# A change to a kernel

A Trainium2 kernel in raw Bass. Each change is traced through the code before it is run; then its result is given, and at the end why.

## The inputs

From the reference program:

~~~python
D_MODEL = 1024
BATCH = 1
SEQ = 512
DEPTH = 1
HEAD_DIM = 64
N_HEADS = D_MODEL // HEAD_DIM
NSA_HEADS = N_HEADS // 2
SWA_HEADS = N_HEADS - NSA_HEADS
NSA_KV = 2
NSA_GROUP = NSA_HEADS // NSA_KV
SWA_KV = 2
SWA_GROUP = SWA_HEADS // SWA_KV
MIX_WIDTH = (NSA_HEADS + SWA_HEADS) * HEAD_DIM
SWA_WINDOW = 128
NSA_WINDOW = 512
CMP_LEN = 32
CMP_STRIDE = 16
CMP_HIDDEN = 256
SLC_BLOCK = 64
SLC_TOPK = 16
NSA_BRANCHES = 3
BAND_QBLOCK = 128
SLC_QCHUNK = 64
D_FF = 2816
CONV_WIDTH = 3
ROPE_THETA = 10000.0
RMS_EPS = 1e-6
NEG = -1e30
BIG = 1e9
IN_SIZES = [
    NSA_HEADS * HEAD_DIM,
    NSA_KV * HEAD_DIM, NSA_KV * HEAD_DIM,
    NSA_KV * HEAD_DIM, NSA_KV * HEAD_DIM,
    NSA_KV * HEAD_DIM, NSA_KV * HEAD_DIM,
    NSA_HEADS * NSA_BRANCHES,
    SWA_HEADS * HEAD_DIM,
    SWA_KV * HEAD_DIM, SWA_KV * HEAD_DIM,
]
IN_WIDTH = int(sum(IN_SIZES))
IN_SPLITS = [int(v) for v in np.cumsum(IN_SIZES)[:-1]]
DEPTH_2 = 2
BLOCK_Q = 128
EPS = 1e-6
NEG_INF = -1e30
def setup_inputs(seed=0):
    out = dict(first_inputs(seed))
    for name, value in second_inputs(seed + 1).items():
        if name != "x":
            out[name + "_2"] = value
    return out
def setup_inputs(seed=0):
    import zlib
    import numpy as np
    out = dict(_drawn_inputs(seed))
    spreads = {}
    factors = {'swa_sinks': 6.745,
     'conv_b': 2.997,
     'l0_mla_q_a_norm_2': 8.0,
     'l0_mla_kv_a_norm_2': 2.849,
     'l0_mla_q_norm_2': 8.0,
     'l0_mla_k_norm_2': 8.0,
     'l1_fox_q_norm_2': 4.805,
     'l1_fox_k_norm_2': 5.897}
    for name, (base, spread) in spreads.items():
        noise = np.random.default_rng([zlib.crc32(name.encode()), seed]).standard_normal(out[name].shape)
        drawn = base * np.exp(spread * noise) if base else spread * noise
        out[name] = __import__('jax').numpy.asarray(drawn.astype(out[name].dtype))
    for name, factor in factors.items():
        out[name] = (out[name] * factor).astype(out[name].dtype)
    return out
~~~

## The kernel

This version passes the check below. Parts that the changes do not touch are left out, as marked.

~~~python
from contextlib import ExitStack
import concourse.bass as bass
from concourse import mybir
P = 128
SEQ = 512
D = 1024
NT = SEQ // P
KD = D // P
DFF = 2816
KF = DFF // P
HD = 64
EPS = 1e-6
NEG = -1e30
W = 512
# ... lines 15 to 17 left out
MQK = 96
# ... lines 19 to 36 left out
        self.sem, self.n, self.base, self.before, self.newest = sem, 0, 0, 0, None
    def own(self):
        self.n += 1
        self.newest = (self.sem, self.base + self.n)
        return self.sem, 1
    def done(self, sem, value):
        self.newest = (sem, value)
        return sem, 1
# ... lines 45 to 47 left out
        self.before, self.n = self.n, 0
# ... lines 49 to 52 left out
def build(nc, A, out):
    top = ExitStack()
    sems = {}
    def sem(name):
        name = shared.get(name, (name, 0))[0]
        if name not in sems:
            sems[name] = top.enter_context(nc.semaphore(name))
        return sems[name]
# ... lines 61 to 86 left out
    def at(name, value):
        name, start = shared.get(name, (name, 0))
        return sem(name), value + start
    def sb(name, shape, dt=F32, ctx=top):
        return ctx.enter_context(nc.sbuf_tensor(name, shape, dt))
# ... lines 92 to 99 left out
    gains = sb("gains", [P, 2, D])
# ... lines 101 to 110 left out
    one = sb("one", [P, 1])
# ... lines 112 to 131 left out
    dump = sb("dump", [P, D], BF16)
    rg = var[:, 28:30]
    lay = ExitStack()
    xt_hi = sb("xt_hi", [P, KD, SEQ], F32R, lay)
    xt_lo = sb("xt_lo", [P, KD, SEQ], F32R, lay)
# ... lines 137 to 145 stand in the diff
    prob = sb("prob", [P, 4, SEQ], F32, lay)
    prob_t = sb("prob_t", [P, 2, SEQ], F32, lay)
    sb_ln = sb("sb_ln", [P, 4, SEQ], F32, lay)
    lay.close()
    lay = ExitStack()
    sb("before_cat", [P, 8 * SEQ], F32, lay)
    cat_e = sb("cat_e", [P, NT, 8 * CMP], F32, lay)
    cat_t = sb("cat_t", [P, NT, 8 * CMP], F32, lay)
    lay.close()
    lay = ExitStack()
# ... lines 156 to 165 left out
    o_ = ExitStack()
# ... lines 167 to 176 left out
    kct = sb("kct", [HD, 2, CMP], F32, u)
    vbd = sb("vbd", [P, 2, 4 * HD], F32, u)
    chid = sb("chid", [P, 2, 256], F32, u)
# ... lines 180 to 204 stand in the diff
    kf = sb("kf", [P, 8, SEQ], F32, u)
    v3 = sb("v3", [P, NT, D], F32, u)
    ck_t = sb("ck_t", [P, SEQ], BF16, u)
    pick8 = sb("pick8", [P, 8], F32, u)
    pick = sb("pick", [P, 8, P], BF16, u)
    o_ = ExitStack()
    tri = sb("tri", [P, P], F32, o_)
    ones = sb("ones", [P, P], F32, o_)
# ... lines 213 to 218 left out
    fox_rooms = dict(inv_t=sb("inv_t", [P, 2, SEQ], F32, u), o_sb=sb("o_sb", [P, 2, SEQ], F32, u),
                     inv_w=sb("inv_w", [P, 8, HD], F32, u), inv=sb("inv", [P, 8], F32, u))
    fox_rooms["p_turn"] = sb("p_turn", [P, 2, 2, 13, P], F32, u)
# ... lines 222 to 234 left out
    u.close()
    u_hold = sb("u_hold", [P, 2 * KF * SEQ], F32, lay)
    top.push(lay.pop_all())
# ... lines 238 to 244 stand in the diff
        return w.rearrange("(k p) c -> p k c", p=P)[:, kts, c0:c0 + n] if isinstance(c0, int) else \
            w.rearrange("(k p) c -> p k c", p=P)[:, kts, bass.ds(c0, n)]
    class Phase:
        def __init__(self, name, g0, groups):
# ... lines 249 to 256 stand in the diff
    for name, n in (("in1", 5), ("cmp", 2), ("out1", 2), ("up1", 11), ("down1", 6), ("in2", 5),
                    ("out2", 2), ("up2", 11), ("down2", 6), ("in3", 7), ("out3", 2), ("up3", 11), ("down3", 6)):
        phases[name] = Phase(name, g, n)
# ... lines 260 to 278 left out
    def sp_group(e, grp, slabs, stride=W):
        STRIDE[0] = stride
        for s, parts in enumerate(slabs):
            SLOT[0] = s
            sp_slab(e, 4 * grp + s, parts)
    def gain_load(e, n, wait=None):
        if wait:
            e.wait_ge(*wait)
        rows = GAINS[n]
        col = 0
        for r in rows:
            w = r.shape[-1]
            e.dma_start(gains[:, n % 2, col:col + w], r.partition_broadcast(P)).then_inc(
                sem(f"gain_full{n % 2}"), 32 // len(rows))
            col += w
# ... lines 294 to 296 left out
    def wait_apart(e, s, value):
        e.wait_ge(s, value)
# ... lines 299 to 301 left out
    def two_kt(w, c0, n):
        return [[(0, cols(w, c0, n, slice(2 * s, 2 * s + 2)))] for s in range(4)]
# ... lines 304 to 318 left out
    def _(e):
        ph = phases
        for t in range(NT):
            e.dma_start(h[:, t, :], A["x"][0, t * P:(t + 1) * P, :]).then_inc(sem(f"h_full{t}"), 16)
# ... lines 323 to 329 left out
        gain_load(e, 1, at("cmp_f", 2))
        gain_load(e, 2)
        with e.Fori(0, 2) as c:
            sp_group(e, c + ph["out1"].g0, two_kt(A["w_out"][0], c * W, W))
        gain_load(e, 3, at("n1_xn", NT))
        def mid1():
            gain_load(e, 4, at("out1_res", NT))
            gain_load(e, 5, at("n3_xn", NT))
# ... lines 338 to 351 stand in the diff
        with e.Fori(1, 6) as c:
            sp_group(e, c + (ph["in3"].g0 + 1), two_kt(A["l1_w_in_2"], c * W, W))
        gain_load(e, 8, at("n6_xn", NT))
        with e.Fori(0, 2) as c:
            sp_group(e, c + ph["out3"].g0, two_kt(A["l1_w_o_2"], c * W, W))
        sp_ffn(e, ph["up3"], ph["down3"], A["l1_w_gate_2"], A["l1_w_up_2"], 0, A["l1_w_down_2"], lambda: None)
# ... lines 358 to 361 left out
    def split_slab(e, grp, s, width):
# ... lines 363 to 367 left out
        e.tensor_scalar(w_hi[:, s, 0:width], r, 1.0, 0.0, ALU.mult, ALU.add).then_inc(split, 1)
        e.wait_ge(split, 2 * n + 1)
        e.tensor_tensor(w_lo[:, s, 0:width], r, w_hi[:, s, 0:width].bitcast(F32), ALU.subtract).then_inc(split, 1)
    def split_cols(e, grp, s, k, n):
# ... lines 372 to 377 left out
        e.tensor_scalar(view(w_hi[:, s, :]), view(raw[:, s % 2, :]), 1.0, 0.0, ALU.mult, ALU.add).then_inc(split, 1)
        e.wait_ge(split, 2 * m + 1)
        e.tensor_tensor(view(w_lo[:, s, :]), view(raw[:, s % 2, :]), view(w_hi[:, s, :].bitcast(F32)),
                        ALU.subtract).then_inc(split, 1)
# ... lines 382 to 390 left out
    def prob_at(g, x):
        n = (4 - g % 4) * P
        if x == 0:
            a = (0, 512, 896, 1152)[g % 4]
            return tok[:, a:a + n]
        if g % 2 == 0:
            a = (1280, None, 1792)[g % 4]
            return tok[:, a:a + n]
        a = (None, 0, None, 384)[g % 4]
        return scratch[:, :, :].rearrange("p a n -> p (a n)")[:, a:a + n]
# ... lines 401 to 407 left out
    class Pairs:
# ... lines 409 to 412 left out
        def is_soft(self, g):
            return g < 4 * self.soft
        def turn_round(self, g):
            return g + (2 if self.is_soft(g) else 3)
        def turned_in(self, r):
            return [g for g in (r - 2, r - 3) if 0 <= g < self.steps and self.turn_round(g) == r]
        def values_round(self, p):
            return 4 * p + (9 if p < self.soft else 10)
        def inverse_round(self, p):
            return self.turn_round(4 * p + 7) if p + 1 < self.pairs else 4 * p + 6
        def pair_in(self, r, of, pairs):
# ... lines 424 to 433 stand in the diff
        def widened(p):
            e.wait_ge(*at(f"{name}_r", p + 1))
            if p:
                e.wait_ge(*at(f"{name}_t", 4 * p + 4))
            e.tensor_copy(inv_w[:, :, :], inv[:, :].unsqueeze(2).broadcast_to([P, 8, HD])).then_inc(sem(f"{name}_iw"), 1)
        def halves(p):
            e.wait_ge(*at(f"{name}_x", p + 1))
            e.tensor_scalar(xt_hi[:, p, :], o_sb[:, p % 2, :], 1.0, 0.0, ALU.mult, ALU.add).then_inc(
                sem(f"{name}_hi"), 1)
# ... lines 443 to 455 stand in the diff
                    widened(p)
            if r in slabs:
                split_slab(e, *slabs[r], SLAB)
# ... lines 459 to 467 stand in the diff
        def one_head(hd, hh):
            e.tensor_copy(q_st[0:rows, hh, :], q_src(hd)).then_inc(sem(f"{ph}_q"), 1)
# ... lines 470 to 473 left out
        with e.Fori(1, iters) as j:
            for hh in range(2):
                e.wait_ge(*at(f"{ph}_qk", 8 * j + (4 * hh - 4)))
# ... lines 477 to 482 left out
    def _(e):
        consts = sem("consts")
        e.memset(ident[:, :], 0.0).then_inc(consts, 1)
        e.memset(one[:, :], 1.0).then_inc(consts, 1)
# ... lines 487 to 504 left out
        ph = phases
# ... lines 506 to 508 left out
        split_all(e, ph["cmp"])
        stage_queries(e, "nsa", lambda hd: heads(qt1, hd if isinstance(hd, int) else hd % 8), HD, 8,
                      [at("in1_tpa", 13), at("in1_tpd", 13), (slab_used, 4 * (ph["cmp"].g0 + 2)), at("cat_s", 1)])
        stage_queries(e, "swa", lambda hd: heads(qt1, hd + 8), HD, 4, [], ("nsa", 64))
        split_all(e, ph["out1"])
        split_all(e, ph["up1"])
        split_down(e, ph["down1"])
# ... lines 516 to 521 stand in the diff
        split_down(e, ph["down2"])
        for s in range(4):
            split_cols(e, ph["in3"].g0, s, 2, W)
# ... lines 525 to 533 left out
        for i, a in enumerate((8, 16, 64, 72, 80)):
            e.tensor_tensor(pick8[:, :], pick8[:, :] if i else ident[:, 0:8], ident[:, a:a + 8], ALU.add).then_inc(picks, 1)
            e.wait_ge(picks, i + 1)
        e.tensor_copy(pick[:, :, :], pick8[:, :].unsqueeze(2).broadcast_to([P, 8, P])).then_inc(picks, 1)
        pool_pairs(e, fox, {9 + 4 * s: (ph["out3"].g0, s) for s in range(4)})
        split_all(e, ph["out3"], 1)
# ... lines 540 to 546 stand in the diff
        alternate([(64 * i, HD, qt1[:, i, :]) for i in range(8)]),
        alternate([(0, HD, kt1[:, 0, :]), (64, HD, kt1[:, 1, :]), (128, HD, vct[:, 0, :]), (192, HD, vct[:, 1, :]),
                   (256, HD, kt1[:, 2, :]), (320, HD, kt1[:, 3, :])]),
# ... lines 550 to 553 left out
    def mla_heads(dst, h0, which):
        return alternate([(MQK * i, MQK, dst[:, h0 + i, :]) for i in range(4)], g_col[0:MQK, which:which + 1])
    T_IN2 = [
        [(0, P, (cq_hi[:, 0, :], cq_lo[:, 0, :]), "s"), (P, P, (cq_hi[:, 1, :], cq_lo[:, 1, :]), "s"),
         (QR, P, (ckv_hi[:, :], ckv_lo[:, :]), "s")],
        alternate([(P * i, P, qs[:, i, :]) for i in range(4)]),
        mla_heads(qm, 0, 0),
# ... lines 561 to 568 stand in the diff
    T_IN3.insert(1, [])
    FOX_CHUNKS = {0: 0, 2: 1, 3: 2, 4: 3}
    def t_plan(t_lists):
        plan, n = [], {"a": 0, "d": 0}
# ... lines 573 to 585 left out
    def pe_turn(e, name, plan, c, tok_waits):
# ... lines 587 to 597 left out
    def pe_project(e, name, chunks, plan, turns, tok_waits, xt, turn, hooks=None):
        g0 = phases[name].g0
# ... lines 600 to 620 left out
        def input_there(t):
            e.wait_ge(*at(f"{xt}_lo", 2 * t + 2))
# ... lines 623 to 637 left out
        for c in range(1, len(chunks)):
            for s in range(chunks[c][2]):
# ... lines 640 to 652 left out
                for x in turns.get((c, s), ()):
                    pe_turn(e, name, plan, x, tok_waits(x))
# ... lines 655 to 764 left out
    def pe_up(e, name, xt, turn):
        g0 = phases[name].g0
# ... lines 767 to 783 left out
        for T, tiles in ((slice(0, SEQ // 2), 2), (slice(SEQ // 2, SEQ), 4)):
            e.wait_ge(*at(f"{xt}_lo", 2 * tiles))
# ... lines 786 to 813 left out
    def is_turned(st, g, y):
        k = turner(st, g, y)
        n = sum(turner(st, gg, yy) == k for gg in range(g + 1) for yy in range(2) if (gg, yy) <= (g, y))
        return at(f"{st.name}_pt{k}", n)
    def turned_probs(st, g, y):
        i = 3 - g % 4
        return st.rooms["p_turn"][:, g // 4 % 2, :, i:4 * i + 1:3, y * HD:(y + 1) * HD].rearrange("p x b n -> p b x n")
    def turned_bank(g, y):
        return bank(4 + y, (4 - g % 4) * P).rearrange("p (b x n) -> p b x n", x=2, n=HD)
    def inverses_turned(st, p):
        return at(f"{st.name}_t", 4 * p + 8) if p < st.pairs - 1 else at(f"{st.name}_ri", 1)
    def turned_inverses(y):
# ... lines 826 to 832 stand in the diff
                e.wait_ge(*at(f"{name}_p", scores_free(g)))
            score(e, g // 4, 3 - g % 4, score_banks(g)).then_inc(sem(f"{name}_s"), 1)
        def turn_probs(g):
# ... lines 836 to 842 stand in the diff
            if g >= 8 and g % 4 == 0 and st.is_soft(g - 8):
                e.wait_ge(*at(f"{name}_ra", g // 4 - 1))
                e.wait_ge(*at(f"{name}_rd", g // 4 - 1))
            for kb in range(4 - g % 4):
                for x in range(2):
                    for y in range(2):
                        r = slice(y * HD, (y + 1) * HD)
# ... lines 850 to 854 left out
        def turn_inverses(p):
            e.wait_ge(*at(f"{name}_iw", p + 1))
            for i in range(NT):
                c = 2 * (3 - i)
                for y in range(2):
                    r = slice(y * HD, (y + 1) * HD)
                    m = e.transpose(turned_inverses(y)[:, i * HD:(i + 1) * HD],
                                    st.rooms["inv_w"][r, c:c + 2, :].rearrange("p c n -> p (c n)"), ident[r, r])
            return m
        def values(p):
            for g in (4 * p + 2, 4 * p + 3):
                for y in range(2):
# ... lines 867 to 872 stand in the diff
                                 st.rooms["p_turn"][:, p % 2, x, 4 * kb:3 * kb + 4, :].rearrange("p b n -> p (b n)"),
                                 start=kb == 0, stop=kb == 3)
            m.then_inc(sem(f"{name}_o"), 1)
# ... lines 876 to 881 stand in the diff
                for s, v in banks:
                    e.wait_ge(s, v)
# ... lines 884 to 887 left out
            if r == st.steps + 2 and st.soft == st.pairs:
                for y in range(2):
                    e.wait_ge(*is_turned(st, st.steps - 1, y))
# ... lines 891 to 901 left out
    def mix_scores(e, p, i, b):
# ... lines 903 to 973 left out
    att = {
        "nsa": dict(name="nsa", iters=8, look=3, dh=HD, band=False, mask=causal,
                    k=lambda hd: heads(kt1, hd // 4 + 2), v=lambda hd: columns(v1, hd // 4),
                    banks=[at("cat_fin", NT)]),
        "swa": dict(name="swa", iters=4, look=3, dh=HD, band=True, mask=causal,
                    k=lambda hd: heads(kt1, hd // 4 + 6), v=lambda hd: columns(v1, hd // 4 + 4),
                    banks=[at("nsa_ofree", 66)]),
    }
    @block.tensor
    def _(e):
# ... lines 984 to 1002 left out
        g0 = phases["cmp"].g0
# ... lines 1004 to 1056 left out
        def x_cq(k, t):
            return cq_hi[:, k, t * P:(t + 1) * P], cq_lo[:, k, t * P:(t + 1) * P]
        def x_ckv(k, t):
# ... lines 1060 to 1071 stand in the diff
        pe_down(e, "down2", "up2", turn("n7"), {1: (0,), 2: (1,)})
        g3 = phases["in3"].g0
        plan = t_plan(T_IN3)
# ... lines 1075 to 1128 left out
    def act_rstd(e, od, name, k, n, a=0, step=1):
# ... lines 1130 to 1133 left out
        e.activation(rstd[:, cs], sq_a[:, cs], ACT.Exp, scale=-0.5).then_inc(*od.done(*at(f"{name}_y", k)))
# ... lines 1135 to 1139 left out
    def act_high(e, od, name, t):
        for i in (2 * t, 2 * t + 1):
            q = i % 2
            e.wait_ge(*at(f"{name}_tp", i + 1))
            e.activation(xt_hi[:, 4 * q:4 * q + 4, t * P:(t + 1) * P],
                         bank(turn_bank(name, i)).rearrange("p (k s) -> p k s", k=4), ACT.Copy).then_inc(
# ... lines 1146 to 1188 left out
    def act_turned(e, od, name, plan, c):
        for i, (cc, (off, w, dst, kind), _, count) in enumerate(plan):
# ... lines 1191 to 1195 left out
            else:
                dst, scale = dst
# ... lines 1198 to 1212 left out
    def act_copies(e, od, name, c, ends, copy, plan, uses_tok):
        for t in range(NT):
            tile_done(e, name, c, t, ends)
            if t == 0 and c == 0:
                e.wait_ge(*at({"in1": "n0", "in2": "n5", "in3": "n7"}[name] + "_tp", 2 * NT))
            if t == 0 and uses_tok:
                before = sum(p[0] < c for p in plan)
                if before:
                    e.wait_ge(*at(f"{name}_tp", before))
            copy(t)
    def act_up(e, od, name, conv_layer):
        g0 = phases[name].g0
        def chunk(gi, even):
            first = isinstance(gi, int) and gi == 0
            for j in range(4):
# ... lines 1228 to 1231 left out
                if conv_layer:
# ... lines 1233 to 1235 left out
                    scale, bias = tap(2), tap(3)
                    if not first:
                        wait_apart(e, *at(f"{name}_lo", 2 * gi + (j % 2 - 1)))
                    e.activation(half_u[:, 2 * (j % 2) + j // 2, :], bank((ODD, EVEN)[even][j]), ACT.Identity,
                                 scale=scale, bias=bias).then_inc(*od.done(*at(f"{name}_s", 4 * gi + (j + 1))))
# ... lines 1241 to 1248 left out
            for k in range(2):
# ... lines 1250 to 1252 left out
                e.activation(high, src, ACT.Copy).then_inc(*od.done(*at(f"{name}_hi", 2 * gi + (k + 1))))
# ... lines 1254 to 1263 left out
    def steps(e, od, cfg, before, body, per):
# ... lines 1265 to 1271 left out
    def act_attend(e, od, cfg):
        name = cfg["name"]
        def probs(j, k):
# ... lines 1275 to 1277 left out
            if cfg["band"]:
                its_sink = column(sink, 2 * j + k // 4)
                wait_apart(e, *at(f"{name}_nm", 8 * j + (k + 1)))
                e.activation(esink[:, c:c + 1], its_sink, ACT.Exp, bias=nmax[:, c:c + 1]).then_inc(*od.own())
# ... lines 1282 to 1289 left out
        def turned(j, k):
# ... lines 1291 to 1294 left out
            e.activation(prob_t[:, k % 2, 0:n], bank(4 + k % 2, n), ACT.Copy).then_inc(
# ... lines 1296 to 1298 left out
    def act_pair_attend(e, od, st):
        name = st.name
        def probs(g):
            n = (4 - g % 4) * P
            for x in range(2):
                src, done = bank(score_banks(g)[x], n), at(f"{name}_p", 2 * g + x + 1)
                if st.is_soft(g):
                    c, d = 2 * (g % 4) + x, 2 * (g % 8) + x
                    e.wait_ge(*at(f"{name}_nm", 2 * g + x + 1))
                    e.activation(prob_at(g, x), src, ACT.Exp, bias=nmax[:, c:c + 1],
                                 accum_out=den[:, d:d + 1]).then_inc(*od.done(*done))
                else:
                    e.wait_ge(*at(f"{name}_s", g + 1))
                    e.activation(prob_at(g, x), src, ACT.Sigmoid, scale=-1.0).then_inc(*od.done(*done))
        def turned(g):
# ... lines 1314 to 1321 stand in the diff
                e.wait_ge(*at(f"{name}_x", p - 1))
            e.activation(st.rooms["inv_t"][:, p % 2, :].rearrange("p (i y n) -> p i y n", i=NT, y=2)[:, :, 1, :],
                         turned_inverses(1).rearrange("p (i n) -> p i n", n=HD), ACT.Copy).then_inc(
                *od.done(*at(f"{name}_ra", p + 1)))
        def high(p):
            e.wait_ge(*at(f"{name}_o", p + 1))
            e.activation(xt_hi[:, p, :], bank(6), ACT.Copy).then_inc(*od.done(*at(f"{name}_shi", p + 1 - st.soft)))
        for r in st.rounds:
            if r == 4 * st.soft and r < st.steps:
                e.preload_act_table(ACT.Sigmoid)
            if not st.is_soft(r) and r < st.steps:
                probs(r)
            for g in st.turned_in(r):
                turned(g)
            for p in st.pair_in(r, st.inverse_round, range(st.soft)):
# ... lines 1337 to 1345 left out
    def _(e):
        od = Order(sem("act_own"))
# ... lines 1348 to 1361 left out
        plan = t_plan(T_IN1)
        g0 = phases["in1"].g0
        def copy1(c):
            cp = sem("in1_copy")
            def put(t):
                last = 4 * c + t + 1
                if c in (0, 3):
                    e.activation(tok3[:, t, 0:W], bank(EVEN[t]), ACT.Copy, scale=0.125).then_inc(*od.done(cp, last))
                elif c == 1:
                    e.activation(tok3[:, t, 0:384], bank(EVEN[t], 384), ACT.Copy).then_inc(*od.own())
                    e.activation(v1[:, t, 0:P], bank(EVEN[t], P, 384), ACT.Copy).then_inc(*od.done(cp, last))
                else:
                    e.activation(tok3[:, t, 0:P], bank(EVEN[t], P), ACT.Copy).then_inc(*od.own())
                    if c == 2:
                        e.activation(gate[:, t, :], bank(EVEN[t], 24, 256), ACT.Exp, scale=-1.0).then_inc(*od.own())
                    v_at = P if c == 2 else 2 * P
                    e.activation(v1[:, t, v_at:v_at + P], bank(EVEN[t], P, P), ACT.Copy).then_inc(*od.done(cp, last))
            return put
        for c in range(5):
            act_copies(e, od, "in1", c, 4 * (g0 + c + 1), copy1(c), plan, True)
            act_turned(e, od, "in1", plan, c)
            if c == 2:
                for kv in range(2):
                    e.wait_ge(*at("cmp_raw", kv + 1))
                    e.activation(f_hi[:, kv, :, :], f_raw[:, kv, :, :], ACT.Copy).then_inc(
# ... lines 1387 to 1396 left out
        for i in range(2):
            e.wait_ge(*at("cat_tp", i + 1))
            e.activation(cat_t[:, 2 * i:2 * i + 2, :].rearrange("p a b -> p (a b)"), bank(6 + i), ACT.Copy).then_inc(
# ... lines 1400 to 1406 left out
        plan = t_plan(T_IN2)
        g2 = phases["in2"].g0
        def copy2(c):
            cp = sem("in2_copy")
            def put(t):
                last = 4 * c + t + 1
                if c == 0:
                    e.activation(tok3[:, t, 0:384], bank(EVEN[t], 384), ACT.Copy).then_inc(*od.own())
                    e.activation(k_rope[:, t, :], bank(EVEN[t], ROPE, 384), ACT.Copy).then_inc(*od.own())
                    if t:
                        e.wait_ge(*od.latest())
                    e.activation(dump[:, 0:QR], bank(EVEN[t], QR), ACT.Square, accum_out=ss[:, t:t + 1]).then_inc(
                        *od.own())
                    e.activation(dump[:, QR:QR + KVR], bank(EVEN[t], KVR, QR), ACT.Square,
                                 accum_out=ss[:, 4 + t:5 + t]).then_inc(*od.done(cp, last))
                elif c in (SQ, SK):
                    e.activation(tok3[:, t, 0:W], bank(EVEN[t]), ACT.Copy, scale=0.125 if c == SQ else 1.0).then_inc(
                        *od.done(cp, last))
                elif c == SV:
                    e.activation(v2[:, t, W:D], bank(EVEN[t]), ACT.Copy).then_inc(*od.done(cp, last))
                elif c in (Q0, Q1):
                    e.activation(tok3[:, t, 0:384], bank(EVEN[t], 384), ACT.Copy).then_inc(*od.done(cp, last))
                    act_head_squares(e, od, "in2", HEAD_CHUNKS[c], t, tok3[:, t, 0:384])
                else:
                    rows = staged("in2", c)[:, t, 0:384].rearrange("p (h d) -> p h d", d=MQK)
                    kv = bank(EVEN[t]).rearrange("p (h d) -> p h d", d=P)
                    e.activation(rows[:, :, 0:HD], kv[:, :, 0:HD], ACT.Copy).then_inc(*od.own())
                    e.activation(rows[:, :, HD:MQK], k_rope[:, t, :].unsqueeze(1).broadcast_to([P, 4, ROPE]),
                                 ACT.Copy).then_inc(*od.own())
                    a = (c == K1) * 4 * HD
                    e.activation(v2[:, t, a:a + 4 * HD].rearrange("p (h d) -> p h d", d=HD), kv[:, :, HD:P],
                                 ACT.Copy).then_inc(*od.done(cp, last))
                    act_head_squares(e, od, "in2", HEAD_CHUNKS[c], t, staged("in2", c)[:, t, 0:384])
# ... lines 1440 to 1450 stand in the diff
        act_out(e, od, "down2", "n7")
        plan = t_plan(T_IN3)
        g3 = phases["in3"].g0
        def copy3(c):
            cp = sem("in3_copy")
            def put(t):
                last = 4 * wide("in3", c) + t + 1
                if c < 5:
                    rows = tok3[:, t, :].rearrange("p (h d) -> p h d", d=HD)
                    e.activation(rows, bank(EVEN[t]).rearrange("p (h d) -> p h d", d=HD), ACT.Copy).then_inc(
                        *od.done(cp, last))
                    act_head_squares(e, od, "in3", FOX_CHUNKS[c], t, rows)
                else:
                    e.activation(v3[:, t, (c - 5) * W:(c - 4) * W], bank(EVEN[t]), ACT.Copy).then_inc(*od.done(cp, last))
            return put
        for c in range(7):
# ... lines 1467 to 1469 left out
            if c == 0:
                e.wait_ge(slab_used, 4 * (g3 + 2))
                e.activation(logit_t[:, :], bank(EVEN[0], SEQ, 0, 16), ACT.Copy).then_inc(
# ... lines 1473 to 1475 left out
                e.activation(a, a, ACT.Exp, scale=-1.0).then_inc(*od.own())
                e.wait_ge(*od.latest())
                e.activation(a, a, ACT.Ln, bias=1.0).then_inc(*od.done(*at("fox_ln", 1)))
# ... lines 1479 to 1484 left out
    def dve_refine(e, od, name, k, n, a=0, step=1):
# ... lines 1486 to 1491 left out
        e.scalar_tensor_tensor(out=r, in0=q, scalar=1.5, in1=r, op0=ALU.add, op1=ALU.mult).then_inc(*od.own())
        e.wait_ge(*od.latest())
    def dve_rstd(e, od, name, k, n, count, a=0, step=1):
        cs = slice(a, a + n * step, step)
        e.tensor_scalar(var[:, cs], ss[:, cs], 1.0 / count, EPS, ALU.mult, ALU.add).then_inc(
            *od.done(*at(f"{name}_var", k)))
        dve_refine(e, od, name, k, n, a, step)
    def dve_pair_rstd(e, od, name, p, a):
        if name not in WHOLE:
            e.tensor_tensor(ss[:, a:a + 4:2], ss[:, a:a + 4:2], ss[:, a + 1:a + 4:2], ALU.add).then_inc(*od.own())
            e.wait_ge(*od.latest())
        dve_rstd(e, od, name, p + 1, 2, D, a, 2)
    def dve_rows(e, od, name, gain, src, parts, t):
# ... lines 1505 to 1508 left out
        for x in range(parts):
            cs, a = slice(x * D // parts, (x + 1) * D // parts), 2 * t + x
            e.scalar_tensor_tensor(out=xn[:, t % 2, cs], in0=src[:, cs], scalar=rstd[:, a:a + 1],
                                   in1=gains[:, gain % 2, cs], op0=ALU.mult, op1=ALU.mult).then_inc(
                *(od.done(*at(f"{name}_xn", t + 1)) if x == parts - 1 else od.own()))
    def dve_low(e, od, name, t):
        for i in (2 * t, 2 * t + 1):
# ... lines 1516 to 1518 left out
            e.tensor_tensor(xt_lo[:, 4 * q:4 * q + 4, t * P:(t + 1) * P],
                            bank(turn_bank(name, i)).rearrange("p (k s) -> p k s", k=4), hi, ALU.subtract).then_inc(
# ... lines 1521 to 1566 left out
    def dve_turned(e, od, name, plan, c):
        for i, (cc, (off, w, dst, kind), _, count) in enumerate(plan):
# ... lines 1569 to 1574 left out
            else:
                e.wait_ge(*at(f"{name}_tp", i + 1))
                dst, scale = dst
# ... lines 1578 to 1593 left out
    def head_norms(e, od, name, c, nth, k, nh, dh, stride, after, between=None):
# ... lines 1595 to 1613 left out
    def dve_up(e, od, name, conv_layer):
        g0 = phases[name].g0
        per = 4 if conv_layer else 0
        def chunk(gi, even):
            if conv_layer:
                for j in range(4):
# ... lines 1620 to 1623 left out
                    e.wait_ge(*at(f"{name}_s", 4 * gi + (j + 1)))
                    e.scalar_tensor_tensor(out=y[:, 1:], in0=bank((ODD, EVEN)[even][j], W - 1), scalar=tap(1),
                                           in1=y[:, 1:], op0=ALU.mult, op1=ALU.add).then_inc(*od.own())
                    e.wait_ge(*od.latest())
                    e.scalar_tensor_tensor(out=y[:, 2:], in0=bank((ODD, EVEN)[even][j], W - 2), scalar=tap(0),
                                           in1=y[:, 2:], op0=ALU.mult, op1=ALU.add).then_inc(
# ... lines 1630 to 1635 left out
            else:
                for k in range(2):
                    e.wait_ge(*at(f"{name}_s", 2 * gi + (k + 1)))
                    if not (isinstance(gi, int) and gi == 0):
                        e.wait_ge(*at(f"{name}_lo", 2 * gi + (k - 1)))
# ... lines 1641 to 1646 left out
            for k in range(2):
                e.wait_ge(*at(f"{name}_hi", 2 * gi + (k + 1)))
                src = half_u[:, 2 * k + (0 if conv_layer else 1), :]
                e.tensor_tensor(hid_tile(hid_lo, 2 * gi + k), src,
                                hid_tile(hid_hi, 2 * gi + k).bitcast(F32), ALU.subtract).then_inc(
# ... lines 1652 to 1658 left out
        od.newest = at(f"{name}_lo", 22)
    def dve_attend(e, od, cfg, fin_steps, per):
# ... lines 1661 to 1675 left out
        def fin(j, k):
# ... lines 1677 to 1679 left out
            if cfg["band"]:
                e.tensor_tensor(r, den[:, c:c + 1], esink[:, c:c + 1], ALU.add).then_inc(*od.own())
# ... lines 1682 to 1692 left out
    def dve_pair_attend(e, od, st):
        name = st.name
        rooms = st.rooms
        def maxima(g):
            n, c = (4 - g % 4) * P, 2 * (g % 4)
            a, b = score_banks(g)
            e.wait_ge(*at(f"{name}_s", g + 1))
# ... lines 1700 to 1705 left out
                    e.tensor_reduce(nmax[:, c + x:c + x + 1], bank((a, b)[x], n), AX.X, ALU.max, negate=True).then_inc(
                        *od.done(*at(f"{name}_nm", 2 * g + x + 1)))
        def products(g):
# ... lines 1709 to 1718 stand in the diff
            if p:
                e.wait_ge(*at(f"{name}_iw", p))
            e.reciprocal(rooms["inv"][:, :], den[:, 8 * (p % 2):8 * (p % 2) + 8]).then_inc(
                *od.done(*at(f"{name}_r", p + 1)))
        def turned(g):
# ... lines 1724 to 1730 stand in the diff
                          turned_inverses(0).rearrange("p (i n) -> p i n", n=HD)).then_inc(
                *od.done(*at(f"{name}_rd", p + 1)))
        def scaled(p):
# ... lines 1734 to 1736 left out
            if p >= 2:
                e.wait_ge(*at(f"{name}_lo", p - 1))
            e.tensor_tensor(rooms["o_sb"][:, p % 2, :], bank(6), rooms["inv_t"][:, p % 2, :], ALU.mult).then_inc(
                *od.done(*at(f"{name}_x", p + 1)))
        def low(p):
            e.wait_ge(*at(f"{name}_shi", p + 1 - st.soft))
# ... lines 1743 to 1753 stand in the diff
                if r == 4 * p + 4:
                    inverses(p)
            for g in st.turned_in(r):
                turned(g)
            for p in st.pair_in(r, st.inverse_round, range(st.soft)):
                turned_inverse(p)
            for p in range(st.soft):
# ... lines 1761 to 1766 left out
    def _(e):
        od = Order(sem("dve_own"))
# ... lines 1769 to 1773 left out
        e.tensor_scalar(g_col[0:HD, 0:1], g_col[0:HD, 0:1], MQK ** -0.5, None, ALU.mult).then_inc(*od.own())
        e.tensor_scalar(g_mq[:, :], g_mq[:, :], MQK ** -0.5, None, ALU.mult).then_inc(*od.own())
# ... lines 1776 to 1784 left out
        for k in range(2):
            e.tensor_scalar(turn[:, :, :], ang[:, :, :], 0.15915494309189535, 0.25 * k, ALU.mult, ALU.add).then_inc(
# ... lines 1787 to 1794 left out
            for part, src in ((TWO_PI_HI, ang), (TWO_PI_MID, red), (TWO_PI_LO, red)):
                e.scalar_tensor_tensor(out=red[:, :, :], in0=turn[:, :, :], scalar=-part, in1=src[:, :, :],
                                       op0=ALU.mult, op1=ALU.add).then_inc(*od.own())
                e.wait_ge(*od.latest())
            if k:
                e.tensor_scalar(red[:, :, :], red[:, :, :], 1.5707963267948966, None, ALU.add).then_inc(*od.own())
# ... lines 1801 to 1832 left out
        def block_rows_low():
            for kv in range(2):
                e.wait_ge(*at("cmp_fh", kv + 1))
                e.tensor_tensor(f_lo[:, kv, :, :], f_raw[:, kv, :, :], f_hi[:, kv, :, :].bitcast(F32),
                                ALU.subtract).then_inc(*od.done(*at("cmp_f", kv + 1)))
        plan = t_plan(T_IN1)
# ... lines 1839 to 1873 left out
        for i, a in enumerate(halves):
            e.tensor_tensor(a, bank(4 + i).rearrange("p (t h c) -> p t h c", t=2, h=8),
                            c_add[:, 2 * i:2 * i + 2, :].unsqueeze(2).broadcast_to(shape), ALU.add).then_inc(*od.own())
# ... lines 1877 to 1879 left out
            e.tensor_tensor(a, a, rows[i].unsqueeze(3).broadcast_to(shape), ALU.subtract).then_inc(
                *od.done(*at("cat_e", i + 1)))
        for i, a in enumerate(halves):
            e.wait_ge(*at("cat_x", i + 1))
            e.tensor_tensor(a, a, c_01[:, 2 * i:2 * i + 2, :].unsqueeze(2).broadcast_to(shape), ALU.mult).then_inc(
                *od.own())
            e.wait_ge(*od.latest())
            e.tensor_reduce(sums[i], a, AX.X, ALU.add).then_inc(*od.own())
# ... lines 1888 to 1892 left out
            e.tensor_tensor(a, a, sums[i].unsqueeze(3).broadcast_to(shape), ALU.mult).then_inc(
# ... lines 1894 to 1900 left out
        def fin_nsa(j, k, r, free, value):
# ... lines 1902 to 1906 left out
            e.scalar_tensor_tensor(out=o, in0=bank(6 + k % 2, HD), scalar=r, in1=o, op0=ALU.mult,
                                   op1=ALU.add).then_inc(*od.done(free, value))
# ... lines 1909 to 1919 left out
        plan = t_plan(T_IN2)
        e.wait_ge(*at("in2_copy", 4))
        e.tensor_scalar(var[:, 0:4], ss[:, 0:4], 1.0 / QR, EPS, ALU.mult, ALU.add).then_inc(*od.own())
        e.tensor_scalar(var[:, 4:8], ss[:, 4:8], 1.0 / KVR, EPS, ALU.mult, ALU.add).then_inc(
# ... lines 1924 to 1934 left out
        def mla_norms(c):
            nth = HEAD_CHUNKS[c]
            table = m_table[:, nth // 2, :, :, :]
            def rotate_tail(t, v):
# ... lines 1939 to 1945 stand in the diff
                dve_turned(e, od, "in2", plan, step)
        dve_pair_attend(e, od, mix)
        dve_out(e, od, "out2", None, "n6", 6)
        dve_up(e, od, "up2", False)
        dve_out(e, od, "down2", None, "n7", 7)
        def forget_gates():
            e.wait_ge(*at("fox_turned", 1))
            x = decay[:, :, :]
            e.tensor_tensor(x, bank(7, 64, 64).rearrange("p (t h) -> p t h", t=NT),
                            f_bias[:, :].unsqueeze(1).broadcast_to([P, NT, 16]), ALU.add).then_inc(*od.own())
# ... lines 1956 to 1959 left out
            e.scalar_tensor_tensor(out=logf[:, :, :], in0=x, scalar=0.0, in1=logf[:, :, :], op0=ALU.min,
                                   op1=ALU.subtract).then_inc(*od.done(*at("fox_logf", 1)))
# ... lines 1962 to 1967 left out
            for j in range(2):
# ... lines 1969 to 1971 left out
                e.tensor_tensor(part[j + 1], part[j], short, ALU.subtract).then_inc(
# ... lines 1973 to 1976 left out
        plan = t_plan(T_IN3)
# ... lines 1978 to 1987 left out
def shape_constants():
    import numpy as np
    half = HD // 2
    inv = (np.float32(10000.0) ** (-np.arange(half, dtype=np.float32) / np.float32(half))).astype(np.float32)
# ... lines 1992 to 2003 left out
    for name, value in {**inputs, **shape_constants()}.items():
# ... lines 2005 to 2011 left out
~~~

## The check

Each version is built for the chip and then run in the instruction-level simulator with its race detector on. The run must end, and the outputs must be finite and agree with the reference within bounds. A version can fail by a data race, a semaphore race, a deadlock, NaN or inf, wrong values, a read of memory that it has not written, or a refusal by the build. The simulator fills memory that was never written with NaN and refuses most reads of bytes that still belong to an earlier tile. The race detector takes semaphore waits and drains, with what follows from them, as order. Queue order serves between TensorE's matmuls and transposes, except in the row-tile case below; on another engine it does not order a compute instruction's write after an earlier compute instruction's read, whatever the distance. It also counts as data races, when nothing orders them, two engines on one PSUM bank and 32-partition quadrant, reads included; two matmuls from different row tiles of one tiling mode into one bank and quadrant; and two Pool instructions in which different Q7 cores both read or both write the same 16 partitions, the cores being counted from each operand's start partition. A wait on an engine's compute instruction covers its earlier compute instructions. Most reads of SBUF or PSUM bytes last written under another tensor's name are refused, padding included.

## Change 1, to the kernel above

~~~diff
--- before.py
+++ after.py
@@ -137,9 +137,10 @@
     lay.close()
     lay = ExitStack()
     sb("under_first", [P, 4, SEQ], F32, lay)
-    km_a = sb("km_a", [MQK, 4, SEQ], F32, lay)
+    inv_t2 = sb("inv_t2", [P, 2, SEQ], F32, lay)
+    o_sb2 = sb("o_sb2", [P, 2, SEQ], F32, lay)
     sb("under_second", [P, 4, SEQ], F32, lay)
-    km_b = sb("km_b", [MQK, 4, SEQ], F32, lay)
+    v_back = sb("v_back", [P, NT, W], F32, lay)
     lay.close()
     lay = ExitStack()
     q_st = sb("q_st", [P, 2, SEQ], F32, lay)
@@ -180,25 +181,20 @@
     chid_t = sb("chid_t", [P, 2, 2, 62], F32, u)
     u.close()
     u = ExitStack()
-    o_ = ExitStack()
-    qm = sb("qm", [MQK, 8, SEQ], F32, o_)
-    o_.close()
-    o_ = ExitStack()
-    runs = sb("runs", [P, 2, 1284], F32, o_)
-    o_.close()
-    sb("under_qm", [P, 8 * SEQ], F32, u)
+    qm = sb("qm", [MQK, 8, SEQ], F32, u)
     qs = sb("qs", [P, 4, SEQ], F32, u)
     ksb = sb("ksb", [P, 4, SEQ], F32, u)
     v2 = sb("v2", [P, NT, D], F32, u)
+    km_a = sb("km_a", [MQK, 4, SEQ], F32, u)
     o_ = ExitStack()
     ckv_hi = sb("ckv_hi", [P, SEQ], F32R, o_)
     ckv_lo = sb("ckv_lo", [P, SEQ], F32R, o_)
     cq_hi = sb("cq_hi", [P, 2, SEQ], F32R, o_)
     cq_lo = sb("cq_lo", [P, 2, SEQ], F32R, o_)
+    tok_k = [sb(f"tok_k{i}", [P, NT, 4 * MQK], F32, o_) for i in range(2)]
     o_.close()
-    mix_rooms = dict(p_turn=sb("p_turn2", [P, 2, 2, 13, P], F32, u), inv_t=sb("inv_t2", [P, 2, SEQ], F32, u),
-                     o_sb=sb("o_sb2", [P, 2, SEQ], F32, u), inv_w=sb("inv_w2", [P, 8, HD], F32, u),
-                     inv=sb("inv2", [P, 8], F32, u))
+    mix_rooms = dict(p_turn=sb("p_turn2", [P, 2, 2, 13, P], F32, u), inv_t=inv_t2, o_sb=o_sb2,
+                     inv_w=sb("inv_w2", [P, 8, HD], F32, u), inv=sb("inv2", [P, 8], F32, u))
     u.close()
     u = ExitStack()
     qf = sb("qf", [P, 8, SEQ], F32, u)
@@ -238,7 +234,7 @@
     tok3 = tok[:, :].rearrange("p (t n) -> p t n", t=NT)
     f_raw = gains[:, :, :].rearrange("p a n -> p (a n)")[:, 0:2 * CMPS * 62].rearrange(
         "p (k s c) -> p k s c", k=2, s=CMPS)
-    tok_b = gains[:, :, :].rearrange("p a n -> p (a n)")[:, 0:NT * 4 * MQK].rearrange("p (t n) -> p t n", t=NT)
+    km_b = gains[0:MQK, :, :].rearrange("p a (k n) -> p (a k) n", n=SEQ)
     xn = tok[:, 0:2 * D].rearrange("p (s n) -> p s n", s=2)
     half_u = tok[:, 0:4 * W].rearrange("p (s n) -> p s n", s=4)
     def cols(w, c0, n, kts):
@@ -249,8 +245,8 @@
             self.name, self.g0, self.groups = name, g0, groups
     IN1 = [(0, 512), (512, 512), (1024, 280), (1304, 512), (1816, 256)]
     IN2 = [(416, 0, 4, 2), (512, 4, 4, 2), (384, 8, 1, 2), (512, 9, 4, 2), (384, 13, 1, 2), (512, 14, 1, 1),
-           (512, 15, 4, 2), (512, 19, 1, 1)]
-    CQ, SQ, Q0, SK, Q1, K0, SV, K1 = range(8)
+           (512, 15, 1, 1), (512, 16, 4, 2)]
+    CQ, SQ, Q0, SK, Q1, K0, K1, SV = range(8)
     HEAD_CHUNKS = {Q0: 0, Q1: 1, K0: 2, K1: 3}
     g = 0
     phases = {}
@@ -338,14 +334,14 @@
         sp_ffn(e, ph["up1"], ph["down1"], A["w_up"][0], A["w_up"][0], DFF, A["w_down"][0], mid1)
         qw, kw, iw = A["l0_mla_w_q_up_2"], A["l0_mla_w_kv_up_2"], A["l0_w_in_2"]
         slabs = (two_kt(iw, 0, 416) + two_kt(iw, 416, W) + [[(0, cols(qw, 0, 384, slice(0, 2)))]] + two_kt(iw, 928, W)
-                 + [[(0, cols(qw, 384, 384, slice(0, 2)))], [(0, cols(kw, 0, W, slice(0, 1)))]]
-                 + two_kt(iw, 1440, W) + [[(0, cols(kw, W, W, slice(0, 1)))]])
+                 + [[(0, cols(qw, 384, 384, slice(0, 2)))], [(0, cols(kw, 0, W, slice(0, 1)))],
+                    [(0, cols(kw, W, W, slice(0, 1)))]] + two_kt(iw, 1440, W))
         for i in range(ph["in2"].groups):
             sp_group(e, ph["in2"].g0 + i, slabs[4 * i:4 * i + 4])
-        gain_load(e, 6, at("in2_tp", 27))
+        sp_group(e, ph["out2"].g0, two_kt(A["l0_w_o_2"], 0, W))
+        gain_load(e, 6, at("mix_s", 16))
         gain_load(e, 7)
-        with e.Fori(0, 2) as c:
-            sp_group(e, c + ph["out2"].g0, two_kt(A["l0_w_o_2"], c * W, W))
+        sp_group(e, ph["out2"].g0 + 1, two_kt(A["l0_w_o_2"], W, W))
         sp_ffn(e, ph["up2"], ph["down2"], A["l0_w_gate_2"], A["l0_w_up_2"], 0, A["l0_w_down_2"], lambda: None)
         sp_group(e, ph["in3"].g0, two_kt(A["l1_w_in_2"], 0, W))
         sp_group(e, ph["in3"].g0 + 1, two_kt(A["l1_w_in_2"], 3 * D, 16))
@@ -424,10 +420,6 @@
             return [p for p in pairs if of(p) == r]
     fox = Pairs("fox", 8, 8, fox_rooms)
     mix = Pairs("mix", 4, 8, mix_rooms)
-    RUN_AT = (0, 513, 898, 1155)
-    def run_at(g, x):
-        a, n = RUN_AT[g % 4], (4 - g % 4) * P
-        return runs[:, x, a:a + n + 1]
     def pool_pairs(e, st, slabs):
         name, rooms = st.name, st.rooms
         inv_w, inv, o_sb = rooms["inv_w"], rooms["inv"], rooms["o_sb"]
@@ -443,13 +435,6 @@
             e.wait_ge(*at(f"{name}_hi", p + 1))
             e.tensor_tensor(xt_lo[:, p, :], o_sb[:, p % 2, :], xt_hi[:, p, :].bitcast(F32), ALU.subtract).then_inc(
                 sem(f"{name}_lo"), 1)
-        def sticks(g):
-            for x in range(2):
-                u = 2 * (g - 4 * st.soft) + x + 1
-                e.wait_ge(*at(f"{name}_sc", u))
-                r = run_at(g, x)
-                n = (4 - g % 4) * P
-                e.tensor_tensor(prob_at(g, x), r[:, 1:n + 1], r[:, 0:n], ALU.subtract).then_inc(sem(f"{name}_w"), 1)
         for r in st.rounds:
             for p in range(st.soft):
                 if r == 4 * p + 5:
@@ -459,9 +444,6 @@
             for p in range(st.soft):
                 if r == max(4 * p + 11, st.inverse_round(p) + 2):
                     halves(p)
-            if st.is_soft(r - 1) or r - 1 >= st.steps:
-                continue
-            sticks(r - 1)
     def stage_queries(e, ph, q_src, rows, iters, ready, before=None):
         for s, v in ready:
             e.wait_ge(s, v)
@@ -516,6 +498,12 @@
         for n, slab0, slabs, k in IN2:
             for i in range(slab0, slab0 + slabs):
                 split_cols(e, ph["in2"].g0 + i // 4, i % 4, k, n)
+        e.wait_ge(*at("in2_copy", 32))
+        e.memset(v_back[0:1, 0, :], 0.0).then_inc(sem("v_first"), 1)
+        e.wait_ge(*at("v_first", 1))
+        e.wait_ge(*at("v_back", 32))
+        for t in range(NT):
+            e.tensor_tensor(v2[:, t, W:D], v2[:, t, W:D], v_back[:, t, :], ALU.subtract).then_inc(sem("v_step"), 1)
         pool_pairs(e, mix, {3 + 4 * s: (ph["out2"].g0, s) for s in range(4)})
         split_all(e, ph["out2"], 1)
         split_all(e, ph["up2"])
@@ -540,7 +528,7 @@
         split_all(e, ph["up3"])
         split_down(e, ph["down3"])
     def staged(name, c):
-        return tok_b if name == "in2" and c == K0 else tok3
+        return tok_k[c - K0] if name == "in2" and c in (K0, K1) else tok3
     def alternate(items, scale=None):
         return [(off, w, (dst, scale), "ad"[i % 2]) for i, (off, w, dst) in enumerate(items)]
     T_IN1 = [
@@ -561,8 +549,8 @@
         alternate([(P * i, P, ksb[:, i, :]) for i in range(4)]),
         mla_heads(qm, 4, 0),
         mla_heads(km_a, 0, 1),
+        mla_heads(km_b, 0, 1),
         [],
-        mla_heads(km_b, 0, 1),
     ]
     T_IN3 = [alternate([(P * i, P, (qf, kf)[c // 2][:, 4 * (c % 2) + i, :]) for i in range(4)],
                        g_col[:, 2 + c // 2:3 + c // 2]) for c in range(4)] + [[], []]
@@ -826,7 +814,7 @@
         return bank(4 + y, NT * HD, P)
     def output_free(st, p):
         return at(f"{st.name}_x", p + 1) if p < st.soft else at(f"{st.name}_slo", p + 1 - st.soft)
-    def pe_pair_attend(e, st, score, value, start, banks):
+    def pe_pair_attend(e, st, score, value, start, banks, later=()):
         name = st.name
         def scores(g):
             if g >= 2:
@@ -836,7 +824,7 @@
             if st.is_soft(g):
                 e.wait_ge(*at(f"{name}_p", 2 * g + 2))
             else:
-                e.wait_ge(*at(f"{name}_w", 2 * (g - 4 * st.soft) + 2))
+                e.wait_ge(*at(f"{name}_sc", 2 * (g - 4 * st.soft) + 2))
             if g:
                 for y in range(2):
                     e.wait_ge(*is_turned(st, g - 1, y))
@@ -867,6 +855,8 @@
                     e.wait_ge(*is_turned(st, g, y))
             if p:
                 e.wait_ge(*output_free(st, p - 1))
+            if p == st.soft:
+                e.wait_ge(*at("v_step", NT))
             for kb in range(4):
                 for x in range(2):
                     m = e.matmul(ps[x * HD:(x + 1) * HD, 6 * W + kb * P:7 * W], value(p, x, kb),
@@ -876,6 +866,9 @@
         for s, v in start:
             e.wait_ge(s, v)
         for r in st.rounds:
+            if r == 1:
+                for s, v in later:
+                    e.wait_ge(s, v)
             if r < st.steps:
                 scores(r)
             if r == 1:
@@ -1060,12 +1053,13 @@
             return ckv_hi[:, t * P:(t + 1) * P], ckv_lo[:, t * P:(t + 1) * P]
         x2 = {Q0: x_cq, Q1: x_cq, K0: x_ckv, K1: x_ckv}
         pe_project(e, "in2", [(*chunk, x2.get(c, x_model)) for c, chunk in enumerate(IN2)], t_plan(T_IN2),
-                   {(SQ, 2): (CQ,), (Q0, 0): (SQ,), (SK, 2): (Q0,), (Q1, 0): (SK,), (SV, 1): (Q1,), (SV, 3): (K0,)},
+                   {(SQ, 2): (CQ,), (Q0, 0): (SQ,), (SK, 2): (Q0,), (Q1, 0): (SK,), (SV, 1): (Q1,), (SV, 2): (K0,), (SV, 3): (K1,)},
                    lambda c: [at("in2_copy", 4 * c + 4)]
                    + ([at("in2_tok", 4 if c == CQ else 4 * HEAD_CHUNKS[c] + 8)] if c == CQ or c in HEAD_CHUNKS else []),
                    "n5", turn("n5"))
         heads_of = lambda v: lambda p, x, kb: v[:, kb, (2 * p + x) * HD:(2 * p + x + 1) * HD]
-        pe_pair_attend(e, mix, mix_scores, heads_of(v2), [at("in2_tpa", 12), at("in2_tpd", 15), at("in2_copy", 32)], [])
+        pe_pair_attend(e, mix, mix_scores, heads_of(v2), [at("in2_tpa", 10), at("in2_tpd", 13), at("in2_copy", 32)], [],
+                       [at("in2_tpa", 12), at("in2_tpd", 15)])
         pe_out_direct(e, "out2", [at("mix_lo", 2), at("mix_lo", 4), at("mix_slo", 2), at("mix_slo", 4)],
                       turn("n6"), {1: (0,), 2: (1,)})
         pe_up(e, "up2", "n6", turn("n6"))
@@ -1314,8 +1308,11 @@
             for y in range(2):
                 if turner(st, g, y) == "a":
                     e.wait_ge(*at(f"{name}_t", g + 1))
-                    e.activation(turned_probs(st, g, y), turned_bank(g, y), ACT.Copy).then_inc(
-                        *od.done(*is_turned(st, g, y)))
+                    if st.is_soft(g):
+                        op = e.activation(turned_probs(st, g, y), turned_bank(g, y), ACT.Copy)
+                    else:
+                        op = e.activation(turned_probs(st, g, y), turned_bank(g, y), ACT.Identity, scale=-1.0, bias=1.0)
+                    op.then_inc(*od.done(*is_turned(st, g, y)))
         def inverses(p):
             e.wait_ge(*inverses_turned(st, p))
             if p >= 2:
@@ -1440,11 +1437,14 @@
             return put
         ends = [4 * g2 + s0 + slabs for _, s0, slabs, _ in IN2]
         for c in range(8):
-            act_copies(e, od, "in2", c, ends[c], copy2(c), plan, c not in (K0, SV))
+            act_copies(e, od, "in2", c, ends[c], copy2(c), plan, c not in (K0, K1, SV))
             if c == CQ or c in HEAD_CHUNKS:
                 act_rstd(e, od, "in2", 1 if c == CQ else HEAD_CHUNKS[c] + 2, 8 if c == CQ else 16)
-            for x in {Q1: (), K0: (Q1, K0), SV: ()}.get(c, (c,)):
+            for x in {Q1: (), K0: (), K1: (Q1, K0), SV: (K1,)}.get(c, (c,)):
                 act_turned(e, od, "in2", plan, x)
+        e.wait_ge(*at("in2_copy", 32))
+        e.dma_start(v_back[1:P, :, :], v2[0:P - 1, :, W:D]).then_inc(sem("v_back"), 16)
+        e.dma_start(v_back[0:1, 1:NT, :], v2[P - 1:P, 0:NT - 1, W:D]).then_inc(sem("v_back"), 16)
         act_pair_attend(e, od, mix)
         act_out(e, od, "out2", "n6")
         act_up(e, od, "up2", False)
@@ -1709,10 +1709,8 @@
             n, h = (4 - g % 4) * P, g - 4 * st.soft
             for x in range(2):
                 e.wait_ge(*at(f"{name}_p", 2 * g + x + 1))
-                if h >= 4:
-                    e.wait_ge(*at(f"{name}_w", 2 * (h - 4) + x + 1))
-                e.tensor_tensor_scan(run_at(g, x)[:, 0:n][:, ::-1], prob_at(g, x)[:, ::-1],
-                                     one[:, 0:1].broadcast_to([P, n]), 1.0, ALU.mult, ALU.mult).then_inc(
+                keep = prob_at(g, x)[:, ::-1]
+                e.tensor_tensor_scan(keep, keep, one[:, 0:1].broadcast_to([P, n]), 1.0, ALU.mult, ALU.mult).then_inc(
                     *od.done(*at(f"{name}_sc", 2 * h + x + 1)))
         def inverses(p):
             e.wait_ge(*at(f"{name}_p", 8 * p + 8))
@@ -1724,7 +1722,11 @@
             for y in range(2):
                 if turner(st, g, y) == "d":
                     e.wait_ge(*at(f"{name}_t", g + 1))
-                    e.tensor_copy(turned_probs(st, g, y), turned_bank(g, y)).then_inc(*od.done(*is_turned(st, g, y)))
+                    if st.is_soft(g):
+                        op = e.tensor_copy(turned_probs(st, g, y), turned_bank(g, y))
+                    else:
+                        op = e.tensor_scalar(turned_probs(st, g, y), turned_bank(g, y), -1.0, 1.0, ALU.mult, ALU.add)
+                    op.then_inc(*od.done(*is_turned(st, g, y)))
         def turned_inverse(p):
             e.wait_ge(*inverses_turned(st, p))
             e.tensor_copy(rooms["inv_t"][:, p % 2, :].rearrange("p (i y n) -> p i y n", i=NT, y=2)[:, :, 0, :],
@@ -1743,11 +1745,6 @@
             e.tensor_tensor(xt_lo[:, p, :], bank(6), xt_hi[:, p, :].bitcast(F32), ALU.subtract).then_inc(
                 *od.done(*at(f"{name}_slo", p + 1 - st.soft)))
         for r in st.rounds:
-            if r == 4 * st.soft and r < st.steps:
-                e.wait_ge(*at(f"{name}_s", r + 1))
-                for g in range(r, r + 4):
-                    n = (4 - g % 4) * P
-                    e.memset(runs[:, :, RUN_AT[g % 4] + n:RUN_AT[g % 4] + n + 1], 1.0).then_inc(*od.own())
             if r < st.steps:
                 (maxima if st.is_soft(r) else products)(r)
             for p in range(st.soft):
@@ -1939,7 +1936,7 @@
                 swapped_halves(e, od, v[:, :, HD:MQK], 4, ROPE // 2, table[:, 0, t, :], table[:, 1, t, :], rot,
                                lambda: od.done(*at("in2_tok", 4 * nth + t + 5)))
             head_norms(e, od, "in2", c, nth, nth + 2, 4, MQK, MQK, rotate_tail)
-        for step in (CQ, SQ, (Q0,), Q0, SK, (Q1,), (K0,), Q1, K0, (K1,), K1):
+        for step in (CQ, SQ, (Q0,), Q0, SK, (Q1,), (K0,), (K1,), Q1, K0, K1):
             if isinstance(step, tuple):
                 mla_norms(step[0])
             else:
~~~

### Trace

**1. Hunks in order.**
- `inv_t2` and `o_sb2` replace `km_a` in the overlay of `xt_hi`/`xt_lo`. `v_back` replaces `km_b`.
- `runs` goes. `qm` and `km_a` live in `u`. Two `tok_k` tiles lie under `p_turn2`.
- `km_b` becomes a view of `gains`.
- IN2 runs K1 before SV, and the SP slabs follow.
- Gain load 6 waits for `mix_s` 16, between the two out2 groups.
- Pool loses `sticks` and its `mix_w` increments. It gains a memset and four subtractions into `v2`.
- PE waits on `mix_sc` instead of `mix_w`, and on `v_step` before pair 4. The start waits are split in two.
- ACT and DVE evacuate `1 - x` for the non-soft pairs. ACT issues two DMAs into `v_back`.
- The scan runs in place, and the memsets of `runs` go.

**2. Is the algebra right?** The old weights were R[j+1]-R[j], with R[n]=1. The new sum is Σ(1-R[j])(V[j]-V[j-1]), with V[-1]=0. Expanded, it is V[n-1] - R[0]V[0] + Σ_{j≥1} R[j](V[j-1]-V[j]), the Abel form of the old sum. Keys whose keep factor is 1 right of the diagonal give 1-R=0. The evacuations compute -x+1 after the transpose, element by element. The values agree.

**3. Is `v_back` complete and ordered?** Rows 1..127 come from `v2[0:P-1, :, W:D]`, row 0 tiles 1..3 from `v2[P-1:P, 0:NT-1, W:D]`, and row 0 tile 0 from the memset. These are disjoint and cover all the bytes. Pool waits `v_first` 1 and `v_back` 32; the two DMAs give 16 each, so 32 is the full count. ACT waits for `in2_copy` 32 first, so the in2 matmuls that read `xt_lo` are complete. The subtractions alter only `v2[..., W:D]`. Soft pairs 0..3 read columns 0..511, and pair 4 waits for `v_step` 4. This closes.

**4. In2 order.** The slab starts are 0, 4, 8, 9, 13, 14, 15, 16, and the end is 20. The SP list has K1 at 15 and SV at 16..19. Turned counts: CQ has 3 on DVE, and each of six other chunks has 2 on each engine, so the totals are a 12 and d 15. Before K1 they are 10 and 13, as the new start list says. `scores(0)` needs the first heads only. Round 1 waits 12 and 15. Whether the K1 turn banks meet `score_banks(0)` is decided in left-out lines; that stays open.

**5. `tok_k` space.** The `o_` area is 512+512+1024+1024+2·1536 = 6144 words per partition. `p_turn2` has 2·2·13·128 = 6656, so the area fits beneath it. The first p_turn write follows a PE transpose issued after the K1 transposes. That order covers the old reads.

**6. `km_b` in `gains`.** Its size is 4·512 = 2048 words, equal to 2·D. MLA heads 4..7 are used by soft pairs 2 and 3, g 8..15. `gain_load(e, 6, at("mix_s", 16))` waits for all of these scores, and load 7 follows that wait on the same queue. Out2 group 0 is sent before the wait, so Pool's splits at rounds 3..15 have their data. No cycle shows here.

**7. The in-place scan.** ACT writes `prob_at(g)`, DVE waits `mix_p`, and PE waits `mix_sc`. Is the slot reused too soon by g+4? `turn_round(g)` is g+3 for non-soft g, so the transposes precede the scores of g+4 on PE. ACT waits for `mix_s` g+5. This is ordered.

**8. What do `inv_t2` and `o_sb2` lie under?** `lay` begins with `xt_hi` (8·512 words), then `xt_lo`. The overlay begins with `under_first`, 4·512. So:
- `inv_t2[:,0]`, `inv_t2[:,1]` = `xt_hi[:,4]`, `xt_hi[:,5]`
- `o_sb2[:,0]`, `o_sb2[:,1]` = `xt_hi[:,6]`, `xt_hi[:,7]`
- `v_back` = `xt_lo[:,4:8]`

`mix = Pairs("mix", 4, 8, mix_rooms)` has non-soft pairs 4..7, and `high(p)` writes `xt_hi[:, p, :]`. The new rooms therefore lie where the non-soft outputs go.

**9. `high(4)` and `high(5)` against `inv_t2`.** `values(4)` waits `output_free(3)` = `mix_x` 4, which is DVE's last multiply by `inv_t2`. `high(4)` waits `mix_o` 5. These are ordered. `low(4)` writes `xt_lo[:,4]`, over `v_back`, after `v_step` 4. That is ordered as well.

**10. `high(6)` against `o_sb2[:,0]`.** Its last readers are on Pool: `halves(2)` reads `o_sb[:, 0, :]` twice, once into `xt_hi[:,2]` and once into `xt_lo[:,2]`. Its round is max(19, `inverse_round(2)`+2). `inverse_round(2)` is `turn_round(15)` = 17, so the round is 19. ACT's `high(6)` waits only `mix_o` 7. What leads from Pool's round 19 to it?
- `values(6)` waits `is_turned` of its steps and `mix_slo` 2. Both come from PE, ACT and DVE.
- `turn_probs` of non-soft g now waits `mix_sc`, a DVE count. The old `mix_w` came from Pool, and `sticks(18)` stood after `halves(2)` in round 19. That edge is gone.
- `turn_inverses(3)` waits `mix_iw` 4, from `widened(3)` in round 17, before `halves(2)`.
- `scaled(3)` waits `mix_lo` 2, which is `halves(1)`.
- `products` lost its `mix_w` wait, and `low` waits `mix_shi` only.
- `v_step` was incremented before `pool_pairs` began.

No printed wait covers `mix_hi` 3 or `mix_lo` 3 before `high(6)`.

**11. `high(7)` against `o_sb2[:,1]`.** `halves(3)` runs in round max(23, `turn_round(19)`+2) = max(23, 24) = 24, after `mix_x` 4. `high(7)` waits `mix_o` 8. The waits on `mix_lo` 4 stand in `pe_out_direct`, after all of the attention's PE work. Nothing orders this read before the ACT write either.

**12. Correction check on engines.** Pool and ACT are separate queues. Likely lateness of round 27 and beyond is only timing; the detector needs a semaphore path. The bodies of `high` and `halves` are printed whole. The left-out lines of the ACT loop could hold a wait, but no printed line shows one.

**13. Weighing.** The arithmetic, the shifted values, the gain room and the space hold. The met fault is the aliasing of `o_sb2` with `xt_hi[:,6:8]`, while the removal of `sticks` cut Pool's link into the non-soft chain. It does not depend on the schedule, because no wait exists. Data would probably come out right by timing, but an ACT write unordered with Pool reads is expected to be reported. The unseen bank choice in step 4 would give the same class. The forecast is a data race.

Verdict before the run: it fails with a data race (chance of passing: 12 in 100).

### Result

The version failed with a data race.

~~~text
RaceCondition: Single-core race (core 0)
WRITE(xt_hi) without proper synchronization with prior op READ(o_sb2) which is Pool instruction #317, but this WRITE is only synchronized with Pool instructions through #315.
Prior Instruction I-1815 :  PL TensorTensor wait:S[mix_hi]>=3 out=[dt.float32r@xt_lo_set+1024:[[4096, 128], [1, 512]]] in=[dt.float32@o_sb2_set:[[1024, 128], [1, 512]], dt.float32@xt_hi_set+1024:[[4096, 128], [1, 512]]] op=AluOpType.subtract  update:S[mix_lo]++1
Current Instruction I-12367 : ACT Activation wait:S[mix_o]>=7 out=[dt.float32r@xt_hi_set+3072:[[4096, 128], [1, 512]]] in=[dt.float32@ps_set+3072:[[4096, 128], [1, 512]], 0, 1, 0] func=ActivationFunctionType.Copy  update:S[mix_shi]++1
~~~

## Trying a fix

Step 10 found this fault. I-1815 is the second instruction of `halves(2)`, reading `o_sb2[:,0]`; I-12367 is `high(6)`, at `xt_hi_set+3072`, which is 6·512. Step 11 names the same slip in `high(7)`. Both ACT writes need Pool's reads counted first: `mix_lo` 3 and 4.

~~~diff
--- before.py
+++ after.py
@@ -1323,4 +1323,6 @@
         def high(p):
             e.wait_ge(*at(f"{name}_o", p + 1))
+            if p >= 6:
+                e.wait_ge(*at(f"{name}_lo", p - 3))
             e.activation(xt_hi[:, p, :], bank(6), ACT.Copy).then_inc(*od.done(*at(f"{name}_shi", p + 1 - st.soft)))
         for r in st.rounds:
~~~

`high(6)` now waits for `mix_lo` 3 and `high(7)` for 4, the last reads of the two `o_sb2` halves. No cycle arises: `halves(3)` needs `mix_x` 4, which `values(4)` already awaited. Pool's increments come in one order. The run had passed the bank choice of step 4 and the start of the non-soft pairs. What remains is a later use of a semaphore shared with the removed `mix_w`, or lost precision in the differenced sum; a pass is more likely. Chance of passing: 77 in 100.

The patched version passed the check.

The patched version passed; it was not run on a chip. The patch cures both pairs: `mix_lo` 3 and 4 are the increments of the last Pool reads of the two halves of `o_sb2`, so the order is no wider than needed. Nothing of the change is taken back; ACT only loses the freedom to reach `high(6)` or `high(7)` before those reads. The pass also bears out the forecast that no cycle arises. The call lines of `high` are left out.

## Why change 1 failed

The check takes semaphore waits, not lateness, as order between a Pool read and an ACT write of the same bytes. Before the change these lines needed no such order: `o_sb2` had its own room in `u`, apart from `xt_hi`. The Trainium skill's architecture page calls unsynchronised concurrent access to one memory a real hazard and says that the engines synchronise only through semaphores; whether the write would ever overtake the read was not run.

The trace in hindsight. The forecast was right, by the right cause. Steps 8 and 10 decided it, and they hold. Step 4 left the turn banks open and step 12 allowed for an unseen ACT wait; the message settles the latter for `high(6)`, and the passing run raises nothing on the banks. Step 13's "probably come out right by timing" is a guess that was not run. Step 11's second pair, `high(7)` against `o_sb2[:,1]`, was not reported by itself, since the run stopped at the first; it is likely real.

To carry over. When two buffers come to share bytes, list at each change of owner the old one's last reads and writes on every engine, and follow the waits, and queue order where it serves, from each to the new one's writes. Where the same change deletes an engine's steps, check which of those paths ran through their increments.
